# A change to a kernel

A Trainium2 kernel in raw Bass. Each change is traced through the code before it is run; then its result is given, and at the end why.

## The inputs

From the reference program:

~~~python
D_MODEL = 2048
BATCH = 1
SEQ = 256
DEPTH = 1
RET_HEADS = 8
RET_QK_DIM = 128
RET_V_DIM = 256
RET_QK_WIDTH = RET_HEADS * RET_QK_DIM
RET_V_WIDTH = RET_HEADS * RET_V_DIM
RET_CHUNK = 128
ROPE_BASE = 10000.0
S5_GROUP = 16
S5_WIDTH = D_MODEL // 2
S5_GROUPS = S5_WIDTH // S5_GROUP
S5_STATE = 64
DT_MIN = 1e-3
DT_MAX = 1e-1
D_FF = -(-8 * D_MODEL // (3 * 256)) * 256
NORM_EPS = 1e-6
GN_EPS = 1e-5
IN_SIZES = (RET_QK_WIDTH, RET_QK_WIDTH, RET_V_WIDTH, RET_V_WIDTH, S5_WIDTH, D_MODEL, D_MODEL)
IN_WIDTH = sum(IN_SIZES)
IN_SPLITS = tuple(int(s) for s in np.cumsum(IN_SIZES)[:-1])
BRANCH_WIDTH = D_MODEL // 2
N_BRANCH = 3
ATTN_HEAD_DIM = 128
ATTN_HEADS = BRANCH_WIDTH // ATTN_HEAD_DIM
ATTN_WIDTH = ATTN_HEADS * ATTN_HEAD_DIM
MOBA_BLOCK = 256
MOBA_TOPK = 3
QUERY_CHUNK = 64
GLA_HEADS = 4
GLA_VAL_DIM = BRANCH_WIDTH // GLA_HEADS
GLA_KEY_DIM = GLA_VAL_DIM // 2
GLA_KEY_WIDTH = GLA_HEADS * GLA_KEY_DIM
GLA_VAL_WIDTH = GLA_HEADS * GLA_VAL_DIM
CONV_K = 3
def setup_inputs(seed=0):
    out = dict(first_inputs(seed))
    for name, value in second_inputs(seed + 1).items():
        if name != "x":
            out[name + "_2"] = value
    return out
def setup_inputs(seed=0):
    import zlib
    import numpy as np
    out = dict(_drawn_inputs(seed))
    spreads = {}
    factors = {'ssm_a_re': 64.0,
     'norm1_w_2': 3.236,
     'gla_b_2': 8.0,
     'gla_norm_w_2': 40.344,
     'norm2_w_2': 16.528,
     'final_norm_w_2': 8.537}
    for name, (base, spread) in spreads.items():
        noise = np.random.default_rng([zlib.crc32(name.encode()), seed]).standard_normal(out[name].shape)
        drawn = base * np.exp(spread * noise) if base else spread * noise
        out[name] = __import__('jax').numpy.asarray(drawn.astype(out[name].dtype))
    for name, factor in factors.items():
        out[name] = (out[name] * factor).astype(out[name].dtype)
    return out
~~~

## The kernel

This version passes the check below. Parts that the changes do not touch are left out, as marked.

~~~python
from contextlib import ExitStack
import concourse.bass as bass
from concourse import mybir
F32 = mybir.dt.float32
F32R = mybir.dt.float32r
I32 = mybir.dt.int32
ALU = mybir.AluOpType
ACT = mybir.ActivationFunctionType
AX_X = mybir.AxisListType.X
P = 128
T = 256
D = 2048
KT = D // P
HALF = 1024 // P
FF = 5632 // P
HEADS = 8
GLA_HEADS = 4
V_DIM = 256
RANK = 16
# ... lines 20 to 36 left out
    def __init__(self, iters, blocks, outs, summed=False, beside=1):
        self.iters, self.blocks, self.outs, self.summed, self.beside = iters, blocks, outs, summed, beside
        self.opens = False
        self.tiles = [n for kind, n in blocks if kind == W]
        self.asides = len(blocks) - len(self.tiles)
# ... lines 42 to 60 left out
    ph = {
        "ada": Phase(8, [w] * 4, 0, summed=True),
        "u": Phase(2, [w] * 4 + [a] * 2, 4, beside=2),
        "heads": Phase(4, [w, w, w, a, w, w, a, w, w, w, a, w, w, a, w, w, a], 12),
        "ret": Phase(4, [w] * 8, 8),
        "glu": Phase(4, [w, w, a] * 4, 12, beside=2),
# ... lines 67 to 80 left out
        ph[name].opens = True
# ... lines 82 to 93 left out
class Own:
    def __init__(self, eng, sem):
        self.eng, self.sem, self.base, self.per, self.g, self.k, self.shift = eng, sem, 0, 0, 0, 0, 0
    def enter(self, per, g, first=0):
        self.per, self.k = per, 0
        self.g, self.shift = (0, 0) if isinstance(g, int) else (g, first * per)
    def leave(self, times=1):
        assert self.k == self.per, f"{self.k} own steps, {self.per} were stated"
        self.base += self.per * times
        self.per = self.g = self.k = self.shift = 0
# ... lines 104 to 107 left out
    def step(self, ins):
        self.eng.wait_ge(self.sem, self.mark(ins))
        if not self.per:
            self.leave_straight()
    def leave_straight(self):
        self.base, self.k = self.base + self.k, 0
def program(nc, dram, out):
    ph = schedule()
    with ExitStack() as ctx:
        def sb(stack, name, shape, dt=F32):
            return stack.enter_context(nc.sbuf_tensor(name, shape, dt))
# ... lines 119 to 144 left out
        with ExitStack() as block1:
            c_act = sb(block1, "c_act", [P, D])
            with ExitStack() as mixer:
                rope = sb(mixer, "rope_sb", [P, 2, T])
                lag = sb(mixer, "lag_sb", [P, T])
                log_g = sb(mixer, "log_g_sb", [P, HEADS])
                with ExitStack() as shared:
                    sb(shared, "ret_first", [P, HEADS - 2, 2, 2 * T])
                    aside_r = sb(shared, "aside_r", [P, D])
                with ExitStack() as shared:
                    ret = sb(shared, "ret_split", [P, HEADS, 2, 2 * T], F32R)
                merged = sb(mixer, "merged_split", [P, KT, 2 * T], F32R)
                with ExitStack() as shared:
                    sb(shared, "y_ssm_first", [P, HALF // 2, 2 * T])
                    aside_y = sb(shared, "aside_y", [P, D])
                y_ssm = sb(mixer, "y_ssm_split", [P, HALF, 2 * T], F32R)
                with ExitStack() as shared:
                    aside_u = sb(shared, "aside_u", [P, D])
# ... lines 163 to 166 left out
                with ExitStack() as shared:
                    aside_s = sb(shared, "aside_s", [P, D])
# ... lines 169 to 172 left out
                s5_x = [sb(mixer, f"s5_x{i}", [P, 2, T]) for i in range(2)]
                s5_y = sb(mixer, "s5_y", [P, T])
# ... lines 175 to 183 stand in the diff
                    scores = sb(retention, "scores", [P, 384])
                    o_t = sb(retention, "o_t", [P, 2, T])
                    std = sb(retention, "std", [P, T])
                with ExitStack() as after:
                    m_ret = sb(after, "m_ret", [P, KT, T])
                    gate = sb(after, "gate", [P, T])
                    val_a = sb(after, "val_a", [P, T])
                    val_b = sb(after, "val_b", [P, T])
                with ExitStack() as before:
                    c_tanh_half = sb(before, "c_tanh_half", [P, D])
                    s5_t = sb(before, "s5_t", [P, 12, S5_TILES])
                with ExitStack() as after:
                    y1 = sb(after, "y1", [P, KT, T])
            with ExitStack() as ffn:
                with ExitStack() as shared:
                    sb(shared, "ffn1_first", [P, FF - 8, 2 * T])
                    aside_f = [sb(shared, f"aside_f{k}", [P, D]) for k in range(2)]
# ... lines 201 to 204 left out
        with ExitStack() as block2:
            with ExitStack() as mixer:
                o_att = sb(mixer, "o_att_split", [P, HEADS, 2 * T], F32R)
                o_gla = sb(mixer, "o_gla_split", [P, GLA_HEADS, 2, 2 * T], F32R)
                with ExitStack() as early:
                    ago = sb(early, "ago_sb", [P, 2, T])
                    slopes = sb(early, "slopes_sb", [P, HEADS])
                    causal = sb(early, "causal_sb", [P, 2, P], I32)
                    carry = sb(early, "carry_sb", [P, T])
                    gla_up = sb(early, "gla_up_sb", [RANK, 512])
                    gla_b = sb(early, "gla_b_sb", [P, GLA_HEADS])
                    gla_norm = sb(early, "gla_norm_sb", [P, 2])
                    gla_ad = sb(early, "gla_ad", [RANK, T])
                    ex = sb(early, "ex", [P, 2, T])
                    pre = sb(early, "pre", [P, 2, T])
# ... lines 220 to 225 stand in the diff
                    log_a = sb(early, "log_a", [P, GLA_HEADS, T])
                    a_in = sb(early, "a_in", [P, GLA_HEADS, T])
                    a_out = sb(early, "a_out", [P, GLA_HEADS, T])
                    a_end = sb(early, "a_end", [P, GLA_HEADS, T])
# ... lines 230 to 243 stand in the diff
                    gr_t = sb(early, "gr_t", [P, 2, T])
                    gr_act = sb(early, "gr_act", [P, 2, T])
# ... lines 246 to 251 left out
                    state = [sb(early, f"state{i}", [P, T]) for i in range(3)]
                    go = sb(early, "go", [P, 2, T])
# ... lines 254 to 259 stand in the diff
                        cb = sb(conv, "conv_b", [P, T])
                        cc = sb(conv, "conv_c", [P, T])
                        cu = sb(conv, "conv_u", [P, T])
                        cp = sb(conv, "conv_p", [P, T + 2])
                        cy = sb(conv, "conv_y", [P, T])
# ... lines 265 to 267 left out
            with ExitStack() as ffn:
# ... lines 269 to 302 left out
        gr_tanh, gs_tanh, gb_tanh, mm_done, mm_hi, mm_split = (
            sem(n) for n in ("gr_tanh", "gs_tanh", "gb_tanh", "mm_done", "mm_hi", "mm_split"))
        m_done = sem("m_done")
# ... lines 306 to 317 left out
        def opening(g):
            return isinstance(g, int) and g == 0
        def bodies(eng, p, first=0, last=0):
            for g in range(first):
                yield g
            if p.iters - last == first + 1:
                yield first
            elif p.iters - last > first:
                with eng.Fori(first, p.iters - last) as g:
                    yield g
            for g in range(p.iters - last, p.iters):
                yield g
# ... lines 330 to 332 left out
        S5_TAIL = [m - len(ph["ret"].tiles) for m in S5_Y if m >= len(ph["ret"].tiles)]
# ... lines 334 to 341 left out
        ret_flat = ret[:].rearrange("p h j c -> p (h j) c")
# ... lines 343 to 374 left out
        def _(pe):
            mm = nc.tensor.matmul
            def product(p, g, o, pieces):
                count = p.out_count(g, o)
                dst = acc[o % 2]
                if not isinstance(count, int) or count > 2:
                    pe.wait_ge(evac_done, count - 2)
                for i, (m, t0, n, moving, k0) in enumerate(pieces):
                    whole, s = p.tiles_of(m), m % SLOTS
                    if t0 == 0:
                        pe.wait_ge(lo_done, p.weight_count(g, m))
                    for t in range(n):
                        end = i == len(pieces) - 1 and t == n - 1
                        mm(dst[:], hi[s][:, t0 + t, :], moving[:, k0 + t, :], start=i == 0 and t == 0, stop=False,
                           skip_group_check=True)
                        ins = mm(dst[:, T:], lo[s][:, t0 + t, :], moving[:, k0 + t, 0:T], start=False, stop=end,
                                 skip_group_check=True)
                    if t0 + n == whole:
                        ins.then_inc(slot_free[s], 1)
                    elif i == len(pieces) - 1:
                        ins.then_inc(part_done, 1)
# ... lines 396 to 416 left out
            def s5_steps(name, g, m, tail=False):
# ... lines 418 to 446 left out
            def ret_scores(g, i, n):
                pe.wait_ge(evac_done, ph["heads"].out_count(g, 6 * i - 3))
                for s in range(2):
                    for j in range(2):
                        ins = nc.tensor.transpose(p_turn[:, s * T + j * P:s * T + (j + 1) * P],
                                                  v_t[:, j, s * P:(s + 1) * P], ident[:])
                ins.then_inc(R["turned"], 1)
                pe.wait_ge(R["rope"], n)
                mm(p_score[:, 0:T], qk_rot[:, 1, 0:P], qk_rot[:, 0, :], start=True, stop=True)
                mm(p_score[:, T:T + P], qk_rot[:, 1, P:T], qk_rot[:, 0, P:T], start=True, stop=True).then_inc(R["scored"], 1)
# ... lines 457 to 472 left out
            steps = [ret_scores, ret_values, ret_mean, ret_var]
            p = ph["heads"]
            pe.wait_ge(s5_trig, 1)
            for g in bodies(pe, p, first=1):
                for m in range(12):
                    i, r = divmod(m, 6)
                    product(p, g, m, [(m, 0, 16, h, 0)])
# ... lines 480 to 500 stand in the diff
            def full_width(p, pieces, stage):
                for g in bodies(pe, p):
                    for o in range(4):
                        product(p, g, o, pieces(o))
# ... lines 505 to 512 left out
            def hidden(p, ready=None):
                if ready is not None:
                    opening_pair(p, ready)
                for g in bodies(pe, p, first=ready is not None):
                    for m in range(2 if ready is not None and opening(g) else 0, 8):
                        product(p, g, m, [(m, 0, 16, h, 0)])
# ... lines 519 to 523 left out
            def att_scores(g, i, n, par):
                pe.wait_ge(evac_done, ph["att"].out_count(g, 3 * i - 1))
                for s in range(2):
                    ins = nc.tensor.transpose(p_turn[:, s * P:(s + 1) * P], att_v[par][:, s * P:(s + 1) * P], ident[:])
                ins.then_inc(A["turned"], 1)
                for s in range(2):
                    ins = mm(p_score[:, s * T:(s + 1) * T], att_q[par][:, s * P:(s + 1) * P], att_k[par][:],
# ... lines 531 to 542 left out
            def gate_down():
                pe.wait_ge(B0["lo"], 1)
                for k in range(KT):
                    mm(p_score[0:RANK, :], wa_hi[:, k, :], h[:, k, :], start=k == 0, stop=False, skip_group_check=True)
                    ins = mm(p_score[0:RANK, T:], wa_lo[:, k, :], h[:, k, 0:T], start=False, stop=k == KT - 1,
                             skip_group_check=True)
                ins.then_inc(B0["down"], 1)
            def gate_up():
                pe.wait_ge(B0["ad"], 1)
                for n in range(GLA_HEADS):
# ... lines 553 to 555 left out
            steps = [att_scores, att_turn, att_values]
            p = ph["att"]
            opening_pair(p, 2 * KT)
            for g in bodies(pe, p, first=1):
                for m in range(12):
                    i, r = divmod(m, 3)
                    if not (opening(g) and m < 2):
                        product(p, g, m, [(m, 0, 16, h, 0)])
                    if not (opening(g) and i == 0):
                        steps[r](g, i, 4 * g + i, (i + 1) % 2)
                    elif r == 0:
# ... lines 567 to 574 stand in the diff
                    for j in range(2):
                        nc.tensor.transpose(p_turn[:, s * T + j * P:s * T + (j + 1) * P],
                                            gv_t[:, j, s * P:(s + 1) * P], ident[:])
# ... lines 578 to 605 left out
            steps = {0: gla_scores, 1: gla_states, 3: gla_values, 4: gla_var}
            p = ph["gla"]
            for g in bodies(pe, p, first=1):
# ... lines 609 to 623 stand in the diff
            pe.wait_ge(cv_split, HALF)
            for g in bodies(pe, p):
                for i in range(2):
                    for c in range(2):
                        product(p, g, 5 * i + c, [(4 * i + c, 0, 16, h, 0)])
                    product(p, g, 5 * i + 2, [(4 * i + 2, 0, 8, o_att, 0)])
                    product(p, g, 5 * i + 3, [(4 * i + 2, 8, 8, gla_flat, 0)])
                    product(p, g, 5 * i + 4, [(4 * i + 3, 0, 8, y_conv, 0)])
# ... lines 632 to 637 left out
        def _(act):
# ... lines 639 to 645 left out
            def half_out(p, g, o, m, part=None):
# ... lines 647 to 652 left out
                if not isinstance(count, int) or count > 2:
# ... lines 654 to 660 left out
            def ada_aside(name, g, i, tile):
# ... lines 662 to 666 left out
                run(mod[:, one(tile)], ada_sum[:, 5:6], ACT.Identity, bias=b_ada[:, one(tile)], scale=0.5).then_inc(mod_done, 1)
# ... lines 668 to 672 left out
            def std_of(stage):
# ... lines 674 to 677 left out
                run(rstd[:], p_norm[:, 0:T], ACT.Sqrt, bias=eps[:, 0:1], scale=1.0 / D).then_inc(std_done, 1)
# ... lines 679 to 693 left out
            def start():
# ... lines 695 to 699 left out
                run(c_tanh_half[:], c_act[:], ACT.Tanh, scale=0.5).then_inc(c_tanh, 1)
# ... lines 701 to 717 left out
            def s5_steps(name, g, m, early, tail=False, end=False):
# ... lines 719 to 733 left out
                if not tail and m in S5_Z:
# ... lines 735 to 742 left out
                    run(s5_x[i % 2][:, 1, :], p_z[:, 0:T], COPY, scale=now[:, 34:35]).then_inc(x_half, 1)
                if (S5_TILES // HALF - 1) in [i for i, _ in s5_due(name, g, m)]:
# ... lines 745 to 749 left out
                    run(s5_g[:], s5_g[:], ACT.Tanh, scale=GELU_IN).then_inc(s5_tanh, 1)
                    act.wait_ge(s5_m, n)
                    run(y_ssm[:, ut, 0:T], s5_y[:], COPY, scale=0.5).then_inc(s5_hi, 1)
            def ret_step(r, g, i, n):
                if r == 0:
                    evacuated(ph["heads"], g, 6 * i - 1)
                    run(g_act[:], g_t[:], ACT.Tanh, scale=0.5).then_inc(R["tanh"], 1)
                    act.wait_ge(R["turned"], n)
                    run(v_n[:].rearrange("p s v -> p (s v)"), p_turn[:], COPY).then_inc(R["v_n"], 1)
                elif r == 1:
                    act.wait_ge(R["summed"], n)
                    run(o_t[:].rearrange("p j t -> p (j t)"), p_o[:], COPY).then_inc(R["o"], 1)
                elif r == 2:
                    act.wait_ge(R["dev"], n)
                    run(qk_sin[:], o_t[:], ACT.Square).then_inc(R["sq"], 1)
                elif r == 4:
                    act.wait_ge(R["var"], n)
                    run(std[:], p_norm[:, T:], ACT.Sqrt, bias=eps[:, 1:2], scale=1.0 / V_DIM).then_inc(R["std"], 1)
                elif r == 5:
                    act.wait_ge(R["out"], n)
                    run(ret[:, 2 * g + i - 1, :, 0:T], o_t[:], COPY, scale=0.5).then_inc(R["hi"], 1)
# ... lines 771 to 777 left out
            p = ph["heads"]
            for g in bodies(act, p, first=1):
                own.enter(4, g, first=1)
                for m in range(12):
                    i, r = divmod(m, 6)
                    ahead(p, g, m)
                    s5_steps("heads", g, m, early=True)
                    half_out(p, g, m, m)
                    if not (opening(g) and i == 0):
                        ret_step(r, g, i, 2 * g + i)
                    if r == 3:
                        n = 2 * g + i
                        if not (opening(g) and i == 0):
                            act.wait_ge(R["masked"], n)
                        run(scores[:, 0:T], lag[:], ACT.Exp, scale=log_g[:, one(n)])
# ... lines 793 to 810 stand in the diff
                s5_steps("ret", p.iters, m - 1, early=True, tail=True)
                s5_steps("ret", p.iters, m, early=False, tail=True)
            p = ph["glu"]
            for g in bodies(act, p):
                for i in range(4):
# ... lines 816 to 820 left out
                    run(gate[:], gate[:], ACT.Tanh, scale=0.5).then_inc(gs_tanh, 1)
# ... lines 822 to 825 left out
                    run(val_b[:], val_b[:], ACT.Tanh, scale=0.5).then_inc(gb_tanh, 1)
# ... lines 827 to 829 left out
                    run(merged[:, 4 * g + i, 0:T], val_a[:], COPY, scale=0.5).then_inc(mm_hi, 1)
            def down(p, stage, y, blocks, updates=None):
                for g in bodies(act, p, last=updates == 3):
                    end = updates == 3 and isinstance(g, int)
                    for m in range(4 * blocks):
                        ahead(p, g, m, end)
# ... lines 836 to 842 stand in the diff
                            else:
                                act.wait_ge(y_done, 4 * g + (16 * updates + o + 1))
                            square_of(stage, y[:, 4 * g + o, :], 4 * g + o, o % 2)
            def ffn(p, pair0, dst, first, a, t):
                for g in bodies(act, p, first=p.opens):
                    for i in range(4):
# ... lines 849 to 851 left out
                        if p.asides and i % 2:
                            ada_aside("ffa", g, i, 4 * g + (5 * KT + i))
                        evacuated(p, g, 2 * i)
                        run(t[i % 2][:], a[i % 2][:], ACT.Tanh, scale=0.5).then_inc(f_tanh, 1)
                        half_out(p, g, 2 * i + 1, 2 * i + 1)
                        act.wait_ge(f_done, 4 * g + (pair0 + i + 1))
                        run(dst[:, 4 * g + (first + i), 0:T], a[i % 2][:], COPY, scale=0.5).then_inc(f_hi, 1)
# ... lines 859 to 868 left out
            for dst, name in ((wa_raw, "gla_down"), (ago, "ago"), (slopes, "slopes"), (causal, "chunk_causal"),
# ... lines 870 to 879 left out
            run(wa_hi[:], wa_raw[:], COPY).then_inc(B0["hi"], 1)
            def gate_half():
                act.wait_ge(B0["down"], 1)
                run(gla_ad[:], p_score[0:RANK, T:], COPY).then_inc(B0["half"], 1)
            def gate_decays():
# ... lines 885 to 894 left out
                run(a_out[:], log_a[:], ACT.Exp, scale=-1.0 / GLA_TAU)
                for n in range(GLA_HEADS):
                    for c in range(GLA_CHUNKS):
                        at = slice(64 * c, 64 * c + 64)
                        ins = run(a_end[:, n, at], log_a[:, n, at], ACT.Exp, bias=a_last[:, n, c:c + 1], scale=-1.0 / GLA_TAU)
                ins.then_inc(B0["decays"], 1)
            def att_step(r, g, i, n):
                if r == 0:
                    act.wait_ge(A["turned"], n)
                    run(av_n[:].rearrange("p s v -> p (s v)"), p_turn[:, 0:T], COPY).then_inc(A["v_n"], 1)
                    act.wait_ge(A["max"], n)
                    for s in range(2):
                        ins = run(ex[:, s, :], pre[:, s, :], ACT.Exp, bias=sm[:, 1, s:s + 1], scale=QK_SCALE,
                                  accum_out=sm[:, 2, s:s + 1])
                    ins.then_inc(A["exp"], 1)
                elif r == 1:
                    act.wait_ge(A["p_turned"], n)
                    run(ex_t[:], p_z[:, 0:T + P], COPY).then_inc(A["p_t"], 1)
                else:
                    act.wait_ge(A["summed"], n)
                    run(o_att[:, 4 * g + i - 1, 0:T], p_o[:, 0:T], COPY).then_inc(A["hi"], 1)
            p = ph["att"]
            for g in bodies(act, p, first=1):
                for m in range(12):
# ... lines 919 to 921 left out
                    if not (opening(g) and i == 0):
                        att_step(r, g, i, 4 * g + i)
                    elif r == 0:
# ... lines 925 to 932 stand in the diff
                    run(gr_act[:], gr_t[:], ACT.Tanh, scale=0.5).then_inc(B["tanh"], 1)
                    act.wait_ge(B["turned"], n)
# ... lines 935 to 938 left out
                elif r == 1:
                    act.wait_ge(B["kv"], n)
                    run(state[0][:], p_y[:, 0:T], COPY).then_inc(B["s1"], 1)
                elif r == 3:
# ... lines 943 to 945 left out
                elif r == 4:
                    act.wait_ge(B["var"], n)
                    run(go_std[:], p_norm[:, 0:T], ACT.Sqrt, bias=eps[:, 0:1], scale=1.0 / V_DIM).then_inc(B["std"], 1)
                elif r == 5:
                    act.wait_ge(B["out"], n)
                    for j in range(2):
                        ins = run(o_gla[:, 2 * g + i - 1, j, 0:T], go[:, j, :], COPY, scale=gla_norm[:, j:j + 1])
                    ins.then_inc(B["hi"], 1)
            p = ph["gla"]
            for g in bodies(act, p, first=1):
                for m in range(12):
                    i, r = divmod(m, 6)
                    ahead(p, g, m)
# ... lines 959 to 971 stand in the diff
            p = ph["mrg0"]
            for g in bodies(act, p):
                for m in range(4):
# ... lines 975 to 977 left out
                    run(t0[:, 4 * g + m, :], mg[m % 2][:], ACT.Tanh, scale=0.5).then_inc(t0_done, 1)
            p = ph["mix"]
            for g in bodies(act, p):
                for i in range(2):
# ... lines 982 to 985 left out
                    run(mg[0][:], mg[0][:], ACT.Tanh, scale=0.5)
# ... lines 987 to 989 left out
                    run(mg[1][:], mg[1][:], ACT.Tanh, scale=0.5).then_inc(mt_done, 1)
# ... lines 991 to 995 left out
                    run(mixed[:, 2 * g + i, 0:T], br[0][:], COPY, scale=0.5).then_inc(mx_hi, 1)
# ... lines 997 to 1005 left out
        def _(dve):
# ... lines 1007 to 1017 left out
            def evac(p, g, o, dst, own_use=False):
                count = p.out_count(g, o)
                dve.wait_ge(half_done, count)
                tt(dst, acc[o % 2][:, 0:T], half[o % 2][:], ADD).then_inc(evac_done, 1)
                if own_use:
                    dve.wait_ge(evac_done, count)
# ... lines 1024 to 1033 left out
            def gated(i, n, t0):
                own.step(tt(gain[:, i, :], mod[:, t0:t0 + KT], gains[:, n, :], MUL))
# ... lines 1036 to 1156 left out
            def s5_steps(name, g, m, tail=False):
# ... lines 1158 to 1180 left out
            def ret_before(r, g, i, n):
                if r == 2:
                    dve.wait_ge(R["mean"], n)
                    stt(o_t[:], pair(p_norm[:, 0:T]), -1.0 / V_DIM, o_t[:], MUL, ADD).then_inc(R["dev"], 1)
                elif r == 5:
                    dve.wait_ge(R["std"], n)
                    own.step(v.reciprocal(std[:], std[:]))
                    own.step(tt(o_t[:], o_t[:], pair(std[:]), MUL))
                    tt(o_t[:], o_t[:], g_act[:], MUL).then_inc(R["out"], 1)
            def ret_after(r, g, i, n):
                if r == 0:
                    dve.wait_ge(R["scored"], n)
                    dve.wait_ge(R["decay"], n)
                    stt(scores[:], p_score[:, 0:384], QK_SCALE, scores[:], MUL, MUL).then_inc(R["masked"], 1)
                    dve.wait_ge(R["tanh"], n)
                    stt(g_act[:], g_act[:], 1.0, g_t[:], ADD, MUL)
                elif r == 5:
                    dve.wait_ge(R["hi"], n)
                    done = ret[:, 2 * g + i - 1, :, :]
                    stt(done[:, :, T:], o_t[:], 0.5, done[:, :, 0:T], MUL, SUB).then_inc(R["done"], 1)
# ... lines 1201 to 1207 left out
            p = ph["heads"]
            for g in bodies(dve, p, first=1):
                prev = [not opening(g), True]
                own.enter(2 + len(ADA_AT) + 4 * 3 + 1 + 2 * sum(prev), g, first=1)
                for m in range(12):
                    i, r = divmod(m, 6)
                    n = 2 * g + i
                    s5_last("heads", g, m)
                    if m in ADA_AT:
                        a = ADA_AT.index(m)
                        ada_aside("heads", g, a, 5 * g + (2 * KT + 4 + a))
                    ahead(p, g, m)
                    if prev[i]:
                        ret_before(r, g, i, n)
                    dst = (qk[:, 0, :], qk[:, 1, :], v_t[:, 0, :], v_t[:, 1, :], g_t[:, 0, :], g_t[:, 1, :])[r]
                    if r == 2 and prev[i]:
                        dve.wait_ge(R["turned"], n)
                    evac(p, g, m, dst, own_use=r == 1)
                    if r == 1:
                        rotate()
                    if prev[i]:
# ... lines 1229 to 1257 stand in the diff
                for i in range(4):
                    d = 4 * g + i
                    if i == 0:
                        ahead(p, g, 0)
                    evac(p, g, 3 * i, gate[:])
                    ahead(p, g, 2 * i + 1)
                    evac(p, g, 3 * i + 1, val_a[:])
                    evac(p, g, 3 * i + 2, val_b[:], own_use=True)
                    dve.wait_ge(gb_tanh, d + 1)
                    own.step(stt(val_b[:], val_b[:], 1.0, val_a[:], ADD, MUL))
                    own.step(stt(gate[:], gate[:], 1.0, val_b[:], ADD, MUL))
                    stt(val_a[:], gate[:], 0.5, m_ret[:, d, :], MUL, ADD).then_inc(mm_done, 1)
# ... lines 1270 to 1272 left out
                    stt(merged[:, d, T:], val_a[:], 0.5, merged[:, d, 0:T], MUL, SUB).then_inc(mm_split, 1)
                own.leave(p.iters)
            p = ph["out1"]
            for g in bodies(dve, p):
                own.enter(1, g)
                for o in range(4):
                    ahead(p, g, o)
                    evac(p, g, o, y1[:, 4 * g + o, :])
                    if o == 0:
                        ada_aside("out1", g, 0, 2 * g + (4 * KT + 8))
                own.leave(p.iters)
# ... lines 1284 to 1323 left out
            tt(wa_lo[:], wa_raw[:], wa_hi[:], SUB).then_inc(B0["lo"], 1)
            v.tensor_scalar(gla_norm[:], gla_norm[:], 0.5, None, MUL).then_inc(B0["norm"], 1)
            def gate_sum():
                dve.wait_ge(B0["half"], 1)
                tt(gla_ad[:], p_score[0:RANK, 0:T], gla_ad[:], ADD).then_inc(B0["ad"], 1)
# ... lines 1329 to 1338 left out
            def att_before(r, g, i, n):
                if r == 1:
                    dve.wait_ge(A["exp"], n)
                    own.step(v.reciprocal(sm[:, 3, :], sm[:, 2, :]))
                    for s in range(2):
                        ins = v.tensor_scalar(ex[:, s, :], ex[:, s, :], sm[:, 3, s:s + 1], None, MUL)
                    ins.then_inc(A["p"], 1)
            def att_after(r, g, i, n):
                if r == 0:
                    dve.wait_ge(A["scored"], n)
                    slope = slopes[:, one(4 * g + i - 1)]
                    own.step(stt(pre[:].rearrange("p s t -> p (s t)"), ago[:].rearrange("p s t -> p (s t)"), slope, p_score[:],
                                 MUL, ADD))
                    own.step(v.tensor_reduce(sm[:, 0, :], pre[:], AX_X, ALU.max))
                    v.tensor_scalar(sm[:, 1, :], sm[:, 0, :], -QK_SCALE, None, MUL).then_inc(A["max"], 1)
                elif r == 2:
                    dve.wait_ge(A["hi"], n)
                    done = o_att[:, 4 * g + i - 1, :]
                    tt(done[:, T:], p_o[:, 0:T], done[:, 0:T], SUB).then_inc(A["done"], 1)
            p = ph["att"]
            for g in bodies(dve, p, first=1):
                peeled = opening(g)
                own.enter(3 * (3 if peeled else 4) + 2 * peeled, g, first=1)
                for m in range(12):
                    i, r = divmod(m, 3)
                    prev = not (peeled and i == 0)
                    if prev:
                        att_before(r, g, i, 4 * g + i)
                    ahead(p, g, m)
                    evac(p, g, m, (att_q, att_k, att_v)[r][i % 2][:])
                    if prev:
                        att_after(r, g, i, 4 * g + i)
                    elif r == 0:
                        gate_sum()
# ... lines 1373 to 1381 stand in the diff
            def gla_before(r, g, i, n):
                if r == 5:
                    dve.wait_ge(B["std"], n)
                    own.step(v.reciprocal(go_rstd[:], go_std[:]))
                    own.step(tt(go[:], go[:], pair(go_rstd[:]), MUL))
                    tt(go[:], go[:], gr_act[:], MUL).then_inc(B["out"], 1)
            def gla_after(r, g, i, n):
                head = 2 * g + i - 1
                if r == 0:
                    dve.wait_ge(B["tanh"], n)
                    stt(gr_act[:], gr_act[:], 1.0, gr_t[:], ADD, MUL)
                    dve.wait_ge(B["scored"], n)
                    v.copy_predicated(intra[:].rearrange("p s t -> p (s t)"), causal[:].rearrange("p s t -> p (s t)"),
                                      p_score[:, 0:T]).then_inc(B["intra"], 1)
                elif r == 1:
                    dve.wait_ge(B["s1"], n)
                    own.step(stt(state[1][:], state[0][:], a_in[:, head, 127:128], p_y[:, T:], MUL, ADD))
                    stt(state[2][:], state[1][:], a_in[:, head, 191:192], p_z[:, T:], MUL, ADD).then_inc(B["states"], 1)
                elif r == 5:
                    dve.wait_ge(B["hi"], n)
                    for j in range(2):
                        done = o_gla[:, head, j, :]
                        ins = stt(done[:, T:], go[:, j, :], gla_norm[:, j:j + 1], done[:, 0:T], MUL, SUB)
                    ins.then_inc(B["done"], 1)
# ... lines 1406 to 1416 stand in the diff
                            dve.wait_ge(B["turned"], n)
                    dst = (gq[:], gk[:], gv_t[:, 0, :], gv_t[:, 1, :], gr_t[:, 0, :], gr_t[:, 1, :])[r]
                    evac(p, g, m, dst, own_use=r == 1)
                    if r == 1:
                        stt(q_in[i][:], gq[:], QK_SCALE, a_in[:, n, :], MUL, MUL)
                        tt(k_in[:], gk[:], a_out[:, n, :], MUL)
# ... lines 1423 to 1440 stand in the diff
                        own.step(v.tensor_scalar(cy[:], cp[:, 2:], conv_w[:, ct, 2:3], None, MUL))
                        own.step(stt(cy[:], cp[:, 1:T + 1], conv_w[:, ct, 1:2], cy[:], MUL, ADD))
                        own.step(stt(cy[:], cp[:, 0:T], conv_w[:, ct, 0:1], cy[:], MUL, ADD))
# ... lines 1444 to 1450 stand in the diff
                    ahead(p, g, m)
                    if not (opening(g) and m < 2):
                        dve.wait_ge(t0_done, 4 * g + (m - 1))
                    evac(p, g, m, mg[m % 2][:])
            p = ph["mix"]
            dve.wait_ge(t0_done, KT)
            for g in bodies(dve, p):
                own.enter(2 * 2, g)
                for i in range(2):
                    d = 2 * g + i
                    for r in range(5):
                        if r in (0, 1, 2, 4):
                            ahead(p, g, 4 * i + min(r, 3))
                        evac(p, g, 5 * i + r, (mg + br)[r][:], own_use=r == 4)
# ... lines 1465 to 1473 left out
                own.leave(p.iters)
            def into_residual(name, y, updates, blocks, last=0):
                p = ph[name]
                for g in bodies(dve, p, last=last):
                    for m in range(4 * blocks):
                        ahead(p, g, m, last and isinstance(g, int))
# ... lines 1480 to 1495 left out
        def _(pool):
# ... lines 1497 to 1520 left out
            with pool.Fori(0, S5_TILES // 2) as g:
                own.enter(2 * (3 * len(levels) - 1), g)
# ... lines 1523 to 1542 left out
                own.leave(S5_TILES // 2)
            for g in bodies(pool, ph["glu"]):
                for i in range(4):
                    ada_aside("glu", g, i)
            clear_sum(1)
            for g in bodies(pool, ph["out1"]):
                for o in range(4):
                    if o == 3:
                        ada_aside("out1", g, 1)
                    add_square(4 * g + (KT + o + 1), o % 2)
            for g in bodies(pool, ph["ffa"]):
                for i in (1, 3):
                    ada_aside("ffa", g, i)
            for stage in (3, 5, 6):
                sum_squares(stage)
def weight_tiles(w, col):
    return w[:, col:col + P].reshape(-1, P, P).transpose(1, 0, 2)
def columns(v):
    return v.reshape(-1, P).T
def layouts(i):
    import numpy as np
    ph = schedule()
    a = {k: np.asarray(v) for k, v in i.items()}
    out = {}
    def put(name, blocks):
        p = ph[name]
        flat = np.empty((p.iters, p.words), np.float32)
        it = iter(blocks)
        for g in range(p.iters):
            for off, (kind, n) in zip(p.offsets, p.blocks):
                flat[g, off:off + n * P * P] = next(ada if kind == ADA or p.summed else it).reshape(-1)
        assert next(it, None) is None
        out["w_" + name] = flat
    ada = iter(a["w_ada"][0].T.reshape(96, P, D))
    w_in, w2 = a["w_in"][0], a["w_in_2"][0]
    Q, K, V, G, U, GR, GS = 0, 1024, 2048, 4096, 6144, 7168, 9216
    put("ada", iter(()))
# ... lines 1580 to 1586 stand in the diff
    put("out1", (weight_tiles(a["w_out"][0], P * d) for d in range(KT)))
    ff = a["w_ffn_in"][0]
    pair1 = lambda f: (weight_tiles(ff, P * f), weight_tiles(ff, FF * P + P * f))
    put("ffa", (t for f in range(KT) for t in pair1(f)))
    put("ffb", (t for f in range(KT, FF) for t in pair1(f)))
    def down(w):
        for d in range(KT):
            t = weight_tiles(w, P * d)
# ... lines 1595 to 1597 left out
    put("down1", down(a["w_ffn_out"][0]))
    A3, QG, KG, VG, RG, AD, BG, CG, UC, MG = 0, 3072, 3584, 4096, 5120, 6144, 6160, 7184, 8208, 9232
    put("att", (weight_tiles(w2, A3 + 1024 * r + P * h) for h in range(HEADS) for r in range(3)))
    put("gla", (weight_tiles(w2, c) for h in range(GLA_HEADS)
                for c in (QG + P * h, KG + P * h, VG + 2 * P * h, VG + 2 * P * h + P, RG + 2 * P * h, RG + 2 * P * h + P)))
    put("conv", (weight_tiles(w2, c + P * t) for t in range(HALF) for c in (CG, UC, BG)))
    put("mrg0", (weight_tiles(w2, MG + P * d) for d in range(KT)))
    def mix():
        ba, bg, bc = a["w_br_attn_2"][0], a["w_br_gla_2"][0], a["w_br_conv_2"][0]
        for d in range(KT):
            yield weight_tiles(w2, MG + D + P * d)
            yield weight_tiles(w2, MG + 2 * D + P * d)
            yield np.concatenate([weight_tiles(ba, P * d), weight_tiles(bg, P * d)], 1)
            yield weight_tiles(bc, P * d)
    put("mix", mix())
    put("out2", (weight_tiles(a["w_out_2"][0], P * d) for d in range(KT)))
    put("ff2", (t for f in range(FF) for t in (weight_tiles(a["w_ffn_gate_2"][0], P * f), weight_tiles(a["w_ffn_up_2"][0], P * f))))
    put("down2", down(a["w_ffn_down_2"][0]))
# ... lines 1616 to 1668 left out
~~~

## The check

Each version is built for the chip and then run in the instruction-level simulator with its race detector on. The run must end, and the outputs must be finite and agree with the reference within bounds. A version can fail by a data race, a semaphore race, a deadlock, NaN or inf, wrong values, a read of memory that it has not written, or a refusal by the build. The simulator fills memory that was never written with NaN and refuses most reads of bytes that still belong to an earlier tile.

## Change 1, to the kernel above

~~~diff
--- before.py
+++ after.py
@@ -175,9 +175,9 @@
                 s5_g = sb(mixer, "s5_g", [P, T])
                 with ExitStack() as retention:
                     qk = sb(retention, "qk", [P, 2, T])
+                    v_t = sb(retention, "v_t", [P, 2, T])
                     qk_sin = sb(retention, "qk_sin", [P, 2, T])
                     qk_rot = sb(retention, "qk_rot", [P, 2, T])
-                    v_t = sb(retention, "v_t", [P, 2, T])
                     v_n = sb(retention, "v_n", [P, 2, T])
                     g_t = sb(retention, "g_t", [P, 2, T])
                     g_act = sb(retention, "g_act", [P, 2, T])
@@ -220,6 +220,11 @@
                     ex_t = sb(early, "ex_t", [P, 384])
                     av_n = sb(early, "av_n", [P, 2, P])
                     sm = sb(early, "sm", [P, 4, 2])
+                    with ExitStack() as first:
+                        with ExitStack() as shared:
+                            wa_raw = sb(shared, "wa_raw", [P, KT, RANK])
+                        wa_lo = sb(first, "wa_lo", [P, KT, RANK], F32R)
+                        wa_hi = sb(first, "wa_hi", [P, KT, RANK], F32R)
                     a_last = sb(early, "a_last", [P, GLA_HEADS, GLA_CHUNKS])
                 y_conv = sb(mixer, "y_conv_split", [P, HALF, 2 * T], F32R)
                 with ExitStack() as early:
@@ -230,14 +235,6 @@
                 t0 = sb(mixer, "merge0", [P, KT, T])
                 conv_w = sb(mixer, "conv_w_sb", [P, HALF, 3])
                 with ExitStack() as early:
-                    att_q = [sb(early, f"att_q{i}", [P, T]) for i in range(2)]
-                    att_k = [sb(early, f"att_k{i}", [P, T]) for i in range(2)]
-                    att_v = [sb(early, f"att_v{i}", [P, T]) for i in range(2)]
-                    with ExitStack() as first:
-                        with ExitStack() as shared:
-                            wa_raw = sb(shared, "wa_raw", [P, KT, RANK])
-                        wa_lo = sb(first, "wa_lo", [P, KT, RANK], F32R)
-                        wa_hi = sb(first, "wa_hi", [P, KT, RANK], F32R)
                     gq = sb(early, "gq", [P, T])
                     gk = sb(early, "gk", [P, T])
                     gv_t = sb(early, "gv_t", [P, 2, T])
@@ -254,6 +251,9 @@
                     go_sq = sb(early, "go_sq", [P, 2, T])
                     go_std = sb(early, "go_std", [P, T])
                     go_rstd = sb(early, "go_rstd", [P, T])
+                    att_q = [sb(early, f"att_q{i}", [P, T]) for i in range(2)]
+                    att_k = [sb(early, f"att_k{i}", [P, T]) for i in range(2)]
+                    att_v = [sb(early, f"att_v{i}", [P, T]) for i in range(2)]
                 with ExitStack() as late:
                     mixed = sb(late, "mixed_split", [P, KT, 2 * T], F32R)
                     with ExitStack() as conv:
@@ -480,21 +480,23 @@
                     if r < 4 and not (opening(g) and m < 6):
                         steps[r](g, i, 2 * g + i)
                     s5_steps("heads", g, m)
-            for step in steps:
-                step(p.iters, 0, HEADS)
+            ret_scores(p.iters, 0, HEADS)
             p = ph["ret"]
             for g in bodies(pe, p, first=1):
                 for m in range(8):
-                    if m % 2:
+                    if m == 4:
                         pe.wait_ge(R["done"], HEADS)
-                    product(p, g, m, [(m, 0, 16, ret_flat if m % 2 else h, 0)])
+                    product(p, g, m, [(m, 0, 16, ret_flat if m >= 4 else h, 0)])
+                    if opening(g) and m < 3:
+                        steps[m + 1](ph["heads"].iters, 0, HEADS)
                     s5_steps("ret", g, m)
-            for m in S5_TAIL:
-                s5_steps("ret", p.iters, m, tail=True)
             p = ph["glu"]
-            for g in bodies(pe, p):
+            for g in bodies(pe, p, first=1):
                 for i in range(4):
                     product(p, g, 3 * i, [(2 * i, 0, 16, h, 0)])
+                    if opening(g) and i == 0:
+                        for m in S5_TAIL:
+                            s5_steps("ret", ph["ret"].iters, m, tail=True)
                     pe.wait_ge(s5_done, HALF)
                     for c in range(2):
                         product(p, g, 3 * i + 1 + c, [(2 * i + 1, 8 * c, 8, y_ssm, 0)])
@@ -567,8 +569,7 @@
                         gate_down()
                     elif r == 1:
                         gate_up()
-            for step in steps:
-                step(p.iters, 0, HEADS, 1)
+            att_rest = steps
             def gla_scores(g, i, n, par):
                 pe.wait_ge(evac_done, ph["gla"].out_count(g, 6 * i - 3))
                 for s in range(2):
@@ -609,15 +610,21 @@
                 for m in range(12):
                     i, r = divmod(m, 6)
                     product(p, g, m, [(m, 0, 16, h, 0)])
-                    if r in steps and not (opening(g) and i == 0):
+                    if opening(g) and i == 0:
+                        if r < 3:
+                            att_rest[r](ph["att"].iters, 0, HEADS, 1)
+                    elif r in steps:
                         steps[r](g, i, 2 * g + i, (i + 1) % 2)
-            for step in steps.values():
-                step(p.iters, 0, GLA_HEADS, 1)
-            for name in ("conv", "mrg0"):
-                p = ph[name]
-                for g in bodies(pe, p):
-                    for m in range(p.outs):
-                        product(p, g, m, [(m, 0, 16, h, 0)])
+            p = ph["conv"]
+            for g in bodies(pe, p, first=1):
+                for m in range(12):
+                    product(p, g, m, [(m, 0, 16, h, 0)])
+                    if opening(g) and m in steps:
+                        steps[m](ph["gla"].iters, 0, GLA_HEADS, 1)
+            p = ph["mrg0"]
+            for g in bodies(pe, p):
+                for m in range(4):
+                    product(p, g, m, [(m, 0, 16, h, 0)])
             p = ph["mix"]
             pe.wait_ge(A["done"], HEADS)
             pe.wait_ge(B["done"], GLA_HEADS)
@@ -793,18 +800,22 @@
                         run(scores[:, T:], lag[:, 0:P], ACT.Exp, scale=log_g[:, one(n)]).then_inc(R["decay"], 1)
                     s5_steps("heads", g, m, early=False)
                 own.leave(1 if isinstance(g, int) else p.iters - 1)
-            for r in range(6):
-                ret_step(r, p.iters, 0, HEADS)
+            ret_step(0, p.iters, 0, HEADS)
             p = ph["ret"]
             for g in bodies(act, p, first=1, last=1):
                 own.enter(4, g, first=1)
                 for m in range(8):
                     ahead(p, g, m)
                     s5_steps("ret", g, m, early=True, end=isinstance(g, int) and g > 0)
-                    if m % 2:
+                    if 1 <= m <= 4:
                         evacuated(p, g, m - 1)
-                        run(gate[:], gate[:], ACT.Tanh, scale=0.5).then_inc(gr_tanh, 1)
+                        gate_r = m_ret[:, 4 * g + m - 1, :]
+                        run(gate_r, gate_r, ACT.Tanh, scale=0.5).then_inc(gr_tanh, 1)
+                    if opening(g) and m == 3:
+                        ret_step(5, ph["heads"].iters, 0, HEADS)
                     half_out(p, g, m, m)
+                    if opening(g) and m < 3:
+                        ret_step((1, 2, 4)[m], ph["heads"].iters, 0, HEADS)
                     s5_steps("ret", g, m, early=False)
                 own.leave(1 if isinstance(g, int) else p.iters - 2)
             for m in S5_TAIL:
@@ -836,7 +847,7 @@
                         if m % blocks == blocks - 1:
                             o = m // blocks
                             half_out(p, g, o, m)
-                            if p.asides and o == 3:
+                            if p.asides and o == 2:
                                 ada_aside("out1", g, 1, 2 * g + (4 * KT + 9))
                             if updates is None:
                                 evacuated(p, g, o)
@@ -925,8 +936,6 @@
                         gate_half()
                     elif r == 1:
                         gate_decays()
-            for r in range(3):
-                att_step(r, p.iters, 0, HEADS)
             def gla_step(r, g, i, n):
                 if r == 0:
                     evacuated(ph["gla"], g, 6 * i - 1)
@@ -959,13 +968,15 @@
                     half_out(p, g, m, m)
                     if not (opening(g) and i == 0):
                         gla_step(r, g, i, 2 * g + i)
-            for r in range(6):
-                gla_step(r, p.iters, 0, GLA_HEADS)
+                    elif r < 3:
+                        att_step(r, ph["att"].iters, 0, HEADS)
             p = ph["conv"]
-            for g in bodies(act, p):
+            for g in bodies(act, p, first=1):
                 for m in range(12):
                     ahead(p, g, m)
                     half_out(p, g, m, m)
+                    if opening(g) and m < 6:
+                        gla_step(m, ph["gla"].iters, 0, GLA_HEADS)
                     if m % 3 == 2:
                         act.wait_ge(cv_done, 4 * g + (m // 3 + 1))
                         run(y_conv[:, 4 * g + m // 3, 0:T], cy[:], COPY).then_inc(cv_hi, 1)
@@ -1229,29 +1240,33 @@
                         ret_after(r, g, i, n)
                     s5_steps("heads", g, m)
                 own.leave(1 if isinstance(g, int) else p.iters - 1)
-            for r in range(6):
-                ret_before(r, p.iters, 0, HEADS)
-                ret_after(r, p.iters, 0, HEADS)
-            gated(1, 1, 2 * KT)
+            ret_after(0, p.iters, 0, HEADS)
+            last_head = (ph["heads"].iters, 0, HEADS)
             p = ph["ret"]
             for g in bodies(dve, p, first=1):
-                own.enter(4 * 2 + (3 if opening(g) else 4 + 1), g, first=1)
+                own.enter(4 * 2 + (3 + 2 if opening(g) else 4 + 1), g, first=1)
                 for m in range(8):
-                    d = 4 * g + m // 2
                     s5_last("ret", g, m)
                     ahead(p, g, m)
-                    if m % 2:
+                    if opening(g) and m == 1:
+                        ret_before(2, *last_head)
+                    if opening(g) and m == 3:
+                        ret_before(5, *last_head)
+                        ret_after(5, *last_head)
+                    if m < 4:
+                        evac(p, g, m, m_ret[:, 4 * g + m, :])
+                    else:
+                        d = 4 * g + (m - 4)
                         evac(p, g, m, val_a[:], own_use=True)
                         dve.wait_ge(gr_tanh, d + 1)
-                        stt(m_ret[:, d, :], gate[:], 1.0, val_a[:], ADD, MUL).then_inc(m_done, 1)
+                        stt(m_ret[:, d, :], m_ret[:, d, :], 1.0, val_a[:], ADD, MUL).then_inc(m_done, 1)
                         dve.wait_ge(m_done, d + 1)
-                    else:
-                        evac(p, g, m, gate[:])
                     s5_steps("ret", g, m)
                 own.leave(1 if isinstance(g, int) else p.iters - 1)
             for m in S5_TAIL:
                 s5_last("ret", p.iters, m - 1)
                 s5_steps("ret", p.iters, m, tail=True)
+            gated(1, 1, 2 * KT)
             p = ph["glu"]
             for g in bodies(dve, p):
                 own.enter(4 * 2, g)
@@ -1373,9 +1388,6 @@
                     elif r == 1:
                         gate_log()
                 own.leave(1 if peeled else p.iters - 1)
-            for r in range(3):
-                att_before(r, p.iters, 0, HEADS)
-                att_after(r, p.iters, 0, HEADS)
             dve.wait_ge(B0["decays"], 1)
             v.memset(k_dec_n[:], 0.0)
             v.memset(intra[:], 0.0).then_inc(B0["zero"], 1)
@@ -1406,11 +1418,13 @@
             p = ph["gla"]
             for g in bodies(dve, p, first=1):
                 prev = [not opening(g), True]
-                own.enter(3 * sum(prev), g, first=1)
+                own.enter(3 * sum(prev) + 3 * opening(g), g, first=1)
                 for m in range(12):
                     i, r = divmod(m, 6)
                     n = 2 * g + i
                     ahead(p, g, m)
+                    if not prev[i] and r < 3:
+                        att_before(r, ph["att"].iters, 0, HEADS)
                     if prev[i]:
                         gla_before(r, g, i, n)
                         if r == 2:
@@ -1423,18 +1437,21 @@
                         tt(k_dec[:], gk[:], a_end[:, n, :], MUL).then_inc(B["qk"], 1)
                     if prev[i]:
                         gla_after(r, g, i, n)
+                    elif r < 3:
+                        att_after(r, ph["att"].iters, 0, HEADS)
                 own.leave(1 if isinstance(g, int) else p.iters - 1)
-            for r in range(6):
-                gla_before(r, p.iters, 0, GLA_HEADS)
-                gla_after(r, p.iters, 0, GLA_HEADS)
             own.step(v.memset(cp[:, 0:2], 0.0))
             p = ph["conv"]
-            for g in bodies(dve, p):
-                own.enter(4 * 4, g)
+            for g in bodies(dve, p, first=1):
+                own.enter(4 * 4 + 3 * opening(g), g, first=1)
                 for m in range(12):
                     ct, r = 4 * g + m // 3, m % 3
                     ahead(p, g, m)
+                    if opening(g) and m < 6:
+                        gla_before(m, ph["gla"].iters, 0, GLA_HEADS)
                     evac(p, g, m, (cc, cu, cb)[r][:], own_use=r > 0)
+                    if opening(g) and m < 6:
+                        gla_after(m, ph["gla"].iters, 0, GLA_HEADS)
                     if r == 1:
                         own.step(tt(cp[:, 2:], cc[:], cu[:], MUL))
                     elif r == 2:
@@ -1444,7 +1461,7 @@
                         tt(cy[:], cy[:], cb[:], MUL).then_inc(cv_done, 1)
                         dve.wait_ge(cv_hi, ct + 1)
                         tt(y_conv[:, ct, T:], cy[:], y_conv[:, ct, 0:T], SUB).then_inc(cv_split, 1)
-                own.leave(p.iters)
+                own.leave(1 if isinstance(g, int) else p.iters - 1)
             p = ph["mrg0"]
             for g in bodies(dve, p, first=1):
                 for m in range(4):
@@ -1580,7 +1597,8 @@
     put("u", (weight_tiles(w_in, U + P * t) for t in range(HALF)))
     put("heads", (weight_tiles(w_in, c) for h in range(HEADS)
                   for c in (Q + P * h, K + P * h, V + 2 * P * h, V + 2 * P * h + P, G + 2 * P * h, G + 2 * P * h + P)))
-    put("ret", (t for d in range(KT) for t in (weight_tiles(w_in, GR + P * d), weight_tiles(a["w_ret_out"][0], P * d))))
+    put("ret", (weight_tiles(w, c + P * d) for g in range(4) for w, c in ((w_in, GR), (a["w_ret_out"][0], 0))
+                for d in range(4 * g, 4 * g + 4)))
     glu = a["w_s5_glu"][0]
     put("glu", (t for d in range(KT) for t in (weight_tiles(w_in, GS + P * d),
                                                np.concatenate([weight_tiles(glu, P * d), weight_tiles(glu, D + P * d)], 1))))
~~~

### Trace

1. Hunks in order.
 - Retention layout: `v_t` moves beside `qk`.
 - Early layout: `wa_raw`/`wa_lo`/`wa_hi` move after `sm`, and `a_last` now overlays them.
 - `att_q`/`att_k`/`att_v` move behind `go_rstd`.
 - PE: the retention tail goes into "ret", which now takes four gates and then four outputs; `S5_TAIL` goes into "glu", the attention tail into "gla", the GLA tail into "conv".
 - ACT: the same moves but for `S5_TAIL`, with the gate tanh in place in `m_ret`. In `down`, `p.asides and o == 3` becomes `o == 2`.
 - DVE: the same moves but for `S5_TAIL`, new own counts, and `gated` later.
 - Host: "ret" weights reordered.

2. Does writing `m_ret` during the retention tail hit live bytes? In KiB: `qk` 0-2, `v_t` 2-4, `qk_sin` 4-6, `qk_rot` 6-8, `v_n` 8-10, `g_t` 10-12, `g_act` 12-14, `scores` 14-15.5, `o_t` 15.5-17.5, `std` 17.5-18.5. `m_ret` is 0-16, `gate` 16-17, `val_a` 17-18. Trip g=0 writes `m_ret[0..3]`, that is `qk` and `v_t`. The PE's last read of `v_t` precedes its `R["scored"]` increment, and `ret_after(0, ...)` waits for that before the first evacuation. `val_a` is first written at m=4, after `ret_after(5)` has waited `R["hi"]`, which covers ACT's read of `o_t`. Trip g=1 reaches `qk_sin`/`qk_rot`, whose readers finished before `R["std"]`. The overlay holds.

3. Do the gate counts agree? ACT tanhs at m=1..4 on `m_ret[4g+m-1]`, each after `evacuated(p, g, m - 1)`. DVE at m=4 waits `gr_tanh` for 4g+1 (ACT m=1), and at m=7 for 4g+4 (ACT m=4). In the last trip, g=3, the final wait is 16. The host order is GR columns for d=4g..4g+3, then the output weight for the same d, matching `ret_flat if m >= 4 else h`.

4. Can the retention tail in g=0 cycle? PE runs product 0, values, product 1, mean, product 2, var. ACT takes `o` at m=0, `sq` at m=1, `std` at m=2. DVE takes `dev` at m=1 before its evacuation and `out` at m=3. ACT at m=3 waits `R["out"]` before `half_out(3)`; DVE issues `out` before evac 3, then waits `R["hi"]`. PE waits `R["done"]` only at m=4. Each wait points backward. `ret_before(5)` adds two own steps, matching `3 + 2`.

5. Does `S5_TAIL` after glu product 0 block? DVE and ACT still run it before their glu `ahead` calls, so product 0 needs the first glu tile to have been split by an earlier "ret" call. The body of `ahead` is left out; its name and its `end` argument on the last phase suggest it does reach forward. This stays a minor open point.

6. Do the block 2 overlays hold? `a_last` covers the start of `wa_lo`. PE reads `wa_lo` in `gate_down`, and `B0["down"]` leads to `B0["half"]` and then to `gate_sum`, ahead of `gate_log` on the DVE. The early bytes through `sm` are 13952, and the two wa tiles bring them to 16000, under `y_conv`'s 16384. During conv g=0, `y_conv[0]` (m=2) covers `ago`, and `y_conv[1]` (m=5) covers `causal`, last read by DVE at m=0. `gla_norm`, near byte 6192, lies in `y_conv[3]`, written at m=11, after its m=5 readers.

7. Do the attention and GLA tails agree? In gla g=0, r=0..2, PE follows each product with `att_rest[r]`, ACT follows `half_out`, and DVE surrounds the evacuation. Own steps number 2 at r=0 and 1 at r=1, matching `3 * opening(g)`. The PE's first GLA transposes come at m=6, behind evac m=3, which follows DVE's `att_after(2)` and its wait on `A["hi"]`; `p_turn` and `p_o` are free. In conv, GLA steps 0, 1, 3, 4 follow products, with own steps 1 at m=1 and 2 at m=5, again 3. `B["std"]` at ACT m=4 precedes DVE m=5. These agree.

8. Now the `down` hunk. Who else takes part in `ada_aside("out1", g, 1, ...)`? The Pool code, unchanged, reads:
 `if o == 3: ada_aside("out1", g, 1)`
 `add_square(4 * g + (KT + o + 1), o % 2)`.
 Pool's call takes no tile number. ACT's call takes one and ends with `run(mod[:, one(tile)], ada_sum[:, 5:6], ...)`, the final value of that tile. The same pairing appears in "ffa", i = 1 and 3. So Pool prepares the product and ACT finishes it. The waits inside ACT's version (662 to 666) are left out, but a correct `mod` column requires Pool's part first.

9. Run g=0 of "out1". ACT o=0: `half_out`, `evacuated`, `square_of` number 0. o=1: number 1. Pool adds squares at counts KT+1=17 and 18. ACT o=2: `half_out(p, g, 2, 2)`, then the aside, standing before `square_of(stage, y[:, 2, :], 2, 0)`. It needs Pool's aside for (g=0, i=1). Pool, at o=2, must first execute `add_square(19, 0)`, whose argument counts ACT's square o=2, the nineteenth including stage 0. Pool reaches its aside only at o=3.

10. Could anything break that circle? The square for o=2 has one writer here: `updates is None` sends ACT through `evacuated(p, g, o)` to `square_of`. DVE handles only aside 0, at o=0. The Trainium skill's PSUM page says ScalarE and GpSimd queues are strict FIFO, so ACT cannot run its later square past the stalled aside, nor Pool its aside past the stalled add. Under the old `o == 3`, ACT had issued square 2 before waiting, so Pool could add it and enter o=3, aside first. The move by one output closes a cycle: ACT waits for Pool's aside, and Pool waits for ACT's square.

11. Weighing: the aliases, counts and weight order close on printed lines. The `ahead` question is only possible and would also be a hang. The out1 circle needs no timing luck. The forecast is a deadlock in the first trip of "out1", with ACT at o=2 and Pool in `add_square` for 19; the left-out bodies of the two `ada_aside` functions and `add_square` are the remaining doubt.

Verdict before the run: it deadlocks (chance of passing: 10 in 100).

### Result

The version deadlocked.

~~~text
DeadlockException: Deadlock detected!
simulate(): machine quiescent with 9 timeline(s) still parked — deadlock:
  Core 0: PL waits for ACT, ACT waits for PL.
  The program has branches, so an instruction said to be still to come may never run.
  Core 0: PL is stuck at I-18644 (TensorTensor, kernel.py:1522): sq_done (Sem120) is 18 and must be >= 19. ACT I-11134 (Activation, kernel.py:679) adds 1 on each pass of its loop, and ACT is stuck in that loop at I-11169; 35 more instructions would add to it.
  Core 0: ACT is stuck at I-11169 (Activation, kernel.py:672): aside_mul1 (Sem234) is 8 and must be >= 9. PL I-18651 (TensorTensor, kernel.py:1532) would add 1, but comes 2 instructions after I-18644, where PL is stuck; 2 more instructions would add to it.
  Core 0: PE is stuck at I-3944 (RegisterAlu, just before kernel.py:388): evac_done (Sem111) is 139 and must be >= 140. DVE I-15383 (TensorTensor, kernel.py:1032) adds 1 on each pass of its loop, and DVE is stuck in that loop at I-15446; 149 more instructions would add to it.
  Core 0: SP is stuck at I-18850 (FusedRegOps, just before kernel.py:368): aside_free1 (Sem232) is 10 and must be >= 11. ACT I-11169 (Activation, kernel.py:672) would add 1, but ACT is stuck at it; 4 more instructions would add to i
~~~

## Trying a fix

Steps 8 to 10 found this circle: Pool (PL) sees `sq_done` 18, needs 19; ACT sees `aside_mul1` 8, needs 9. `p.asides and o == 2` set it off. Square 2 must precede ACT's aside; restoring `o == 3` there matches Pool's printed order, while moving Pool would reorder two engines.

~~~diff
--- before.py
+++ after.py
@@ -848,5 +848,5 @@
                             o = m // blocks
                             half_out(p, g, o, m)
-                            if p.asides and o == 2:
+                            if p.asides and o == 3:
                                 ada_aside("out1", g, 1, 2 * g + (4 * KT + 9))
                             if updates is None:
~~~

With `o == 3`, ACT issues the square of output 2 before its aside, so Pool can count 19, enter its own `o == 3` and multiply before it needs the square of output 3. No count, tile number or space changes. The remaining risk is a second fault in "glu" or block 2 that this stop hid, above all in the moved tails and overlays; their printed counts agree, so a pass is likely. Chance of passing: 86 in 100.

The patched version passed the check.

The run confirms that the circle is gone and that the check finds no second fault behind it; the version was not run on a chip. The patch cures the fault and gives up ACT's earlier aside, one hunk of the change. "Square 2 must precede ACT's aside" holds only while Pool's aside stays at `if o == 3:`; moving that line to 2 is the other place to mend. The moved tails and overlays passed together; none was tested alone.

## Why change 1 failed

The deciding rule is that two in-order engines which wait on each other must reach a shared step in a compatible order. It comes from the code order and the message, with the Trainium skill's PSUM page, which calls the ScalarE and GpSimd queues strict FIFO. By the skill's page on hangs, unsatisfiable semaphore waits hang a chip too (not run). In the starting kernel both halves stood at o=3, after square 2 had been issued.

The trace in hindsight. The forecast was right, and steps 8 to 10 decided it.

Those steps inferred Pool's part of the aside, and the wait in `add_square`, from call sites, since the bodies are left out. The message confirms both waits. Step 5's doubt over `ahead` at the "ret" to "glu" border is settled for the simulator: the failing run got past it into "out1", and the patched version keeps that code. The overlays and tails of steps 2 to 7 stand unchanged in the patched version, which passed.

To carry over. When a step shared by two in-order engines is moved on one of them, find its counterpart on the other and check, for every trip from the first on, that neither engine's earlier wait needs an increment the other issues only after the shared step.
